# A change to a kernel

A Trainium2 kernel in Tile. Each change is traced through the code before it is run; then its result is given, and at the end why.

## The inputs

From the reference program:

~~~python
D_MODEL = 1024
BATCH = 1
SEQ = 512
DEPTH = 2
CTX_LEN = 256
GRID_W = 64
N_MOD = 6
RMS_EPS = 1e-6
NEG_INF = -1e30
D_POOL = D_MODEL // 2
POOL_WINDOWS = (2, 4, 8, 16)
D_POOL_GROUP = D_POOL // len(POOL_WINDOWS)
NA_HEAD_DIM = 64
D_NA = D_MODEL - D_POOL
NA_HEADS = D_NA // NA_HEAD_DIM
WIN_R = 8
WIN_C = 16
D_IN_EVEN = D_POOL + 3 * D_NA
RW_HEAD = 64
RW_HEADS = D_MODEL // RW_HEAD
DECAY_LORA = 64
AAA_LORA = 64
GATE_LORA = 128
GN_EPS = 64e-5
D_FF = 4 * D_MODEL
DEPTH_2 = 1
MLA_HEADS = 8
MLA_NOPE = 64
MLA_ROPE = 32
MLA_V = 64
MLA_Q_LORA = 512
MLA_KV_LORA = 256
DIL_HEADS = 8
DIL_HEAD_DIM = 64
DIL_PATTERNS = ((128, 1), (512, 4), (2048, 16))
DIL_WIDTH = DIL_HEADS * DIL_HEAD_DIM
MIX_WIDTH = MLA_HEADS * MLA_V + DIL_WIDTH
IN_COLS = MLA_Q_LORA + MLA_KV_LORA + MLA_ROPE + 3 * DIL_WIDTH
D_FF_2 = 2816
CONV_WIDTH = 3
ROPE_THETA = 10000.0
EPS = 1e-6
Q_BLOCK = 128
NEG_INF_2 = -1e30
_drawn_inputs = setup_inputs
def setup_inputs(seed=0):
    out = dict(first_inputs(seed))
    for name, value in second_inputs(seed + 1).items():
        if name != "x":
            out[name + "_2"] = value
    return out
def setup_inputs(seed=0):
    import zlib
    import numpy as np
    out = dict(_drawn_inputs(seed))
    spreads = {}
    factors = {'ev_rpb': 8.0,
     'rw_w1': 8.0,
     'rw_w2': 8.0,
     'rw_a0': 4.463,
     'rw_a1': 5.624,
     'rw_a2': 5.61,
     'rw_kk': 3.672,
     'rw_lnb': 8.0,
     'b_ada_2': 3.474,
     'g_mix_norm_2': 8.0,
     'g_q_lat_2': 8.0,
     'g_kv_lat_2': 8.0,
     'g_mla_q_nope_2': 8.0,
     'g_mla_q_pe_2': 8.0,
     'g_mla_k_nope_2': 8.0,
     'g_mla_k_pe_2': 8.0,
     'g_dil_q_2': 8.0,
     'g_dil_k_2': 8.0,
     'g_ffn_norm_2': 4.488,
     'b_conv_2': 8.0}
    for name, (base, spread) in spreads.items():
        noise = np.random.default_rng([zlib.crc32(name.encode()), seed]).standard_normal(out[name].shape)
        drawn = base * np.exp(spread * noise) if base else spread * noise
        out[name] = jnp.asarray(drawn.astype(out[name].dtype))
    for name, factor in factors.items():
        out[name] = (out[name] * factor).astype(out[name].dtype)
    return out
~~~

## The kernel

This version passes the check below. Parts that the changes do not touch are left out, as marked.

~~~python
import itertools
import math
from contextlib import ExitStack
import numpy as np
import concourse.bass as bass
import concourse.tile as tile
from concourse import mybir
F32 = mybir.dt.float32
F32R = mybir.dt.float32r
BF16 = mybir.dt.bfloat16
I32 = mybir.dt.int32
AF = mybir.ActivationFunctionType
ALU = mybir.AluOpType
AX = mybir.AxisListType
PSUM = bass.MemoryType.PSUM
DRAM = bass.MemoryType.DRAM
NX, NC_, D = 512, 256, 1024
NT = NX + NC_
NEG = -1e30
WSTART = (0, 8, 24, 32)
CH = 64
def _units(w, kb, cw):
    k, m = w.shape
    assert k == kb * 128 and m % cw == 0
    a = w.reshape(kb, 128, m // cw, cw).transpose(2, 1, 0, 3)
    return np.ascontiguousarray(a).reshape(m // cw, 128, kb * cw)
def _ada_units(w):
    a = w.reshape(2, 4, 128, 24, 256).transpose(3, 0, 2, 1, 4)
    return np.ascontiguousarray(a).reshape(24, 2, 128, 1024)
def _colv(v):
    return np.ascontiguousarray(np.asarray(v, np.float32).reshape(-1, 128).T)
COLS = {}
# ... lines 33 to 46 left out
NCOLS = _cols_layout()
CST = {}
def _consts():
# ... lines 50 to 67 left out
        tt = np.arange(64)
# ... lines 69 to 80 left out
    blk = np.concatenate([strict, incl], 1)
    parts["mscan"] = np.concatenate([blk, blk], 0)
    parts["mdiag"] = np.tile(strict[:32, :32], (4, 1))
# ... lines 84 to 110 left out
CST_ARR = _consts()
# ... lines 112 to 130 left out
    def put(name, arr):
        o, n = COLS[name]
        assert arr.shape == (128, n), (name, arr.shape)
        cols[:, o:o + n] = arr
# ... lines 135 to 209 left out
class Split:
    def __init__(self, pool, groups, tag="h", kb=8):
        self.t = {}
        for g, v, n, o in groups:
            self.t[g] = [pool.tile([128, kb, n], F32R, name=f"{tag}_{g}{p}", tag=f"{tag}_{g}{p}") for p in ("hi", "lo")]
    def tok(self, part, g):
        return self.t[g[0]][part][:, :, g[3] % NX:g[3] % NX + g[2]]
    def __call__(self, k, g):
        return [self.t[g[0]][p][:, k, g[3] % NX:g[3] % NX + g[2]] for p in (0, 1)]
class Prog:
    def __init__(self, tc, ins, out, dbg=None, stages=(0, 1, 2)):
        self.tc, self.nc, self.i, self.out, self.dbg = tc, tc.nc, ins, out, dbg
        self.stages = stages
        self.side = None
    def tap(self, name, ap):
        if self.dbg is not None and name in self.dbg:
            self.nc.sync.dma_start(self.dbg[name], ap)
    def col(self, name, j=0, n=1):
        o, k = COLS[name]
        return self.cols[:, o + j:o + j + n]
    def cst(self, name):
        o, n = CST[name]
        return self.cstt[:, o:o + n]
    def pt(self, tag, shape=(128, 512)):
        return self.psp[tag].tile(list(shape), F32, name=tag, tag=tag)
    def wload(self, src, n, queue=None):
        raw = self.wrp.tile([128, 2048], F32, name="wr", tag="wr")
        (queue or self.nc.sync).dma_start(raw[:, :n], src)
        return raw
    def wsplit(self, src, n=2048, eng=None):
        nc = self.nc
        raw = self.wload(src, n)
        hi = self.wsp.tile([128, 2048], F32R, name="wh", tag="wh")
        lo = self.wsp.tile([128, 2048], F32R, name="wl", tag="wl")
        nc.scalar.copy(hi[:, :n], raw[:, :n])
        (eng or nc.vector).tensor_tensor(lo[:, :n], raw[:, :n], hi[:, :n], ALU.subtract)
        return hi, lo
    def mm3(self, out, lhs, rhs, first=True, last=True):
        mm = self.nc.tensor.matmul
        mm(out, lhs[0], rhs[0], start=first, stop=False)
        mm(out, lhs[0], rhs[1], start=False, stop=False)
        return mm(out, lhs[1], rhs[0], start=False, stop=last)
    def split_sb(self, hi, lo, src):
        self.nc.scalar.copy(hi, src)
        self.nc.vector.tensor_tensor(lo, src, hi, ALU.subtract)
    def rsqrt_small(self, v, n, g=""):
        nc = self.nc
        r = self.small.tile([128, n], F32, name="rs_r", tag=f"rs_r{g}")
        t = self.small.tile([128, n], F32, name="rs_t", tag=f"rs_t{g}")
        nc.scalar.activation(t, v, AF.Sqrt)
        nc.vector.reciprocal(r, t)
        nc.vector.tensor_tensor(t, r, r, ALU.mult)
        nc.vector.tensor_tensor(t, t, v, ALU.mult)
        nc.vector.tensor_scalar(t, t, -0.5, 1.5, ALU.mult, ALU.add)
        nc.vector.tensor_tensor(r, r, t, ALU.mult)
        return r
    def bcast(self, r, n, bc=None, ng=1, rb=None):
        nc = self.nc
        nt = n // 128
        rb = rb or self.tmp.tile([128, 4, 128], F32, name="rb", tag="t")
        nc.vector.tensor_copy(rb[:, :nt, :].rearrange("p t (g k) -> p t g k", g=ng),
                              r.rearrange("p (t g) -> p t g", g=ng).unsqueeze(3).to_broadcast([128, nt, ng, 128 // ng]))
        bc = self.pt("st") if bc is None else bc
        for tt in range(nt):
            nc.tensor.matmul(bc[:, tt * 128:(tt + 1) * 128], rb[:, tt, :], self.cst("ident"), start=True, stop=True)
        return bc
    def norms(self):
        self.bp = self.tc.alloc_tile_pool(name=self.uniq("bp"), bufs=3, side="right")
    def uniq(self, name):
        self.nuniq = getattr(self, "nuniq", 0) + 1
        return f"{name}{self.nuniq}"
    def gt(self, g, tag="t", bufs=None):
        return self.bp.tile([128, 256], F32, name=tag, tag=f"{tag}{g}", bufs=bufs)
    def rms_bc(self, blocks, g, eps=1e-6):
        nc = self.nc
        ps = self.pt(f"s{g}")
# ... lines 286 to 291 left out
        for tt in range(2):
            nc.tensor.transpose(ps[:, 256 + tt * 128:384 + tt * 128], acc[:, tt * 128:(tt + 1) * 128], self.cst("ident"))
        v = self.small.tile([128, 2], F32, name="rms_v", tag=f"rms_v{g}")
# ... lines 295 to 297 left out
        return self.bcast(r, 256, ps, rb=self.gt(g).rearrange("p (t k) -> p t k", t=2))
    def modulate(self, blocks, g, bc, acol, scol, hi, lo, f32=None):
        nc = self.nc
        for i, b in enumerate(blocks):
# ... lines 302 to 310 left out
            nc.vector.scalar_tensor_tensor(lo[:, i, :], t, scol(i), hi[:, i, :], ALU.add, ALU.subtract)
    def residual(self, xs, ys, g, bc, gcol):
        nc = self.nc
        for i, (x, y) in enumerate(zip(xs, ys)):
            t = self.gt(g)
            nc.vector.scalar_tensor_tensor(t, y, gcol(i), bc[:, :256], ALU.mult, ALU.mult)
            nc.vector.tensor_tensor(x, x, t, ALU.add)
    def ada_vec(self, wname, bname, vecs, cgs, mod):
# ... lines 319 to 321 left out
        for cg in cgs:
            acc = [self.adap.tile([128, 256], F32, name=f"acc{v}", tag=f"acc{v}", bufs=self.ada_bufs) for v in range(nv)]
            for kq in range(4):
                raw = self.adap.tile([128, 2, 256], F32, name="adaw", tag="adaw", bufs=2)
# ... lines 326 to 338 left out
    def ada_step(self, acc, w, s, first, dve):
# ... lines 340 to 347 left out
        else:
            t = self.adap.tile([128, 256], F32, name="adat", tag="adat", bufs=3)
            nc.scalar.activation(t, w, AF.Copy, scale=s)
            nc.gpsimd.tensor_tensor(acc, acc, t, ALU.add)
    def ada_pool(self, bufs):
        self.ada_bufs = bufs
        self.adap = self.tc.alloc_tile_pool(name=self.uniq("adap"), bufs=2, side="right")
    def ada_sum(self, cg, acc, bname, mod):
        nc = self.nc
        nv = len(acc)
        ps = self.pt(self.adatag)
        for v in range(nv):
            for m in range(2):
                nc.tensor.transpose(ps[:, (m * nv + v) * 128:(m * nv + v + 1) * 128], acc[v][:, m * 128:(m + 1) * 128], self.cst("ident"))
        t = self.small.tile([128, 4], F32, name="ada_t", tag="ada_t")
        nc.vector.tensor_reduce(t[:, :2 * nv], ps[:, :256 * nv].rearrange("p (a b) -> p a b", b=128), AX.X, ALU.add)
        self.ada_bias(t, cg, nv, bname, mod)
    def ada_bias(self, ps, cg, nv, bname, mod):
        self.nc.vector.tensor_tensor(
            mod[:, cg * 2:(cg + 1) * 2, :], ps[:, :2 * nv].rearrange("p (a b) -> p a b", b=nv),
            self.col(bname, cg * 2, 2).unsqueeze(2).to_broadcast([128, 2, nv]), ALU.add)
    def pump(self, bi):
        if self.side is not None:
            with self.tc.issue_after(bi.ins):
                if next(self.side, 0) == 0:
                    self.side = None
    def drain(self):
        if self.side is not None:
            for _ in self.side:
                pass
            self.side = None
    def ada_first(self, act, mod):
# ... lines 380 to 385 left out
        for cg in range(8):
            if cg == 3:
                self.load_x()
            raws.append(room[cg] if cg < 6 else self.wrp.tile([128, 2048], F32, name="wr", tag="wr"))
            nc.sync.dma_start(raws[-1].rearrange("p (h c) -> p h c", h=2), self.i["ada0"][cg].rearrange("h p c -> p h c"))
        nc.sync.dma_start(self.x, self.i["xT"])
        sums = {}
        for cg in range(8):
# ... lines 394 to 404 left out
            acc = [self.adap.tile([128, 256], F32, name="acc", tag=f"acc{cg}{v}", bufs=1) for v in range(2)]
# ... lines 406 to 410 left out
    def run(self):
        tc, nc = self.tc, self.nc
        with ExitStack() as ctx:
            E = ctx.enter_context
            self.const = E(tc.tile_pool(name="const", bufs=1))
            self.small = E(tc.tile_pool(name="small", bufs=3))
# ... lines 417 to 420 left out
            self.dram = E(tc.tile_pool(name="dram", bufs=1, space=DRAM))
            self.cols = c.tile([128, NCOLS], F32, name="cols")
            nc.sync.dma_start(self.cols, self.i["cols"])
            self.cstt = c.tile([128, 128 + 4 + 6 + 64], F32, name="cst")
            nc.gpsimd.dma_start(self.cstt, self.i["cst"][:, :202])
            self.silu = c.tile([128, 3, 8], F32, name="silu")
            nc.scalar.activation(self.silu, self.cols[:, 0:24].rearrange("p (v k) -> p v k", v=3), AF.Silu)
            self.mod = [c.tile([128, 48, 2], F32, name="mod0"), c.tile([128, 48, 2], F32, name="mod1"),
                        c.tile([128, 48, 1], F32, name="mod2")]
# ... lines 430 to 432 left out
    def load_x(self):
        self.xp = self.tc.alloc_tile_pool(name=self.uniq("xp"), bufs=1, side="right")
        self.x = self.xp.tile([128, 8, NX], F32, name="x")
        self.ctx = self.xp.tile([128, 8, NC_], F32, name="ctx")
        self.nc.sync.dma_start(self.ctx, self.i["cT"])
    def psum(self, **bufs):
        for p in reversed(list(self.psp.values())):
            p.release()
        self.psp = {t: self.tc.alloc_tile_pool(name="ps_" + t, bufs=b, space=PSUM) for t, b in bufs.items()}
    def wpools(self, ctx, nr=2, ns=2):
        self.wrp = ctx.enter_context(self.tc.tile_pool(name="wrp", bufs=nr))
        if ns:
            self.wsp = ctx.enter_context(self.tc.tile_pool(name="wsp", bufs=ns))
    def vecs01(self):
        return self.silu[:, 0:2, :].rearrange("p v k -> p k v")
    def groups(self):
        return (("c", 1, NC_, NX), ("x", 0, NX, 0))
    def halves(self, groups):
        return tuple((g, v, 256, o + h) for g, v, n, o in groups for h in range(0, n, 256))
    def stream(self, g):
        _, v, n, o = g
        return [self.ctx[:, i, :] if v else self.x[:, i, o:o + n] for i in range(8)]
    def pair_order(self, a, fine):
        first, rest = fine[0], fine[1:]
        if len(fine) == 2:
            return [(a, fine[0]), (a + 1, fine[0]), (a, fine[1]), (a + 1, fine[1])]
        return [(a, first), (a + 1, first)] + [(u, g) for u in (a, a + 1) for g in rest]
    def ngcol(self, layer, i):
        return lambda j: self.col("ng", (layer * 4 + i) * 8 + j)
    def make_cols(self, layer, gname, part, idx, add1):
        nc = self.nc
        mod = self.mod[layer]
        nv = mod.shape[2]
        t = self.const.tile([128, 8, nv], F32, name=f"mc{layer}_{part}_{idx}")
        g = gname.unsqueeze(2).to_broadcast([128, 8, nv])
        m = mod[:, part * 8:(part + 1) * 8, :]
        if add1:
            nc.vector.scalar_tensor_tensor(t, m, 1.0, g, ALU.add, ALU.mult)
        else:
            nc.vector.tensor_tensor(t, m, g, ALU.mult)
        return t
    def layer0(self):
        tc, nc = self.tc, self.nc
        with ExitStack() as ctx:
            E = ctx.enter_context
            self.wpools(ctx)
            act = E(tc.tile_pool(name="l0act", bufs=1))
            ap = tc.alloc_tile_pool(name="l0att", bufs=1)
            kv = tc.alloc_tile_pool(name="l0kv", bufs=1)
# ... lines 482 to 498 left out
            yp = tc.alloc_tile_pool(name="l0y", bufs=1, side="right")
            y = yp.tile([128, 8, NT], F32, name="y", tag="y")
# ... lines 501 to 521 left out
        def finish(g):
            gi, v = fine.index(g), g[1]
            if g[0] not in h:
                h[g[0]] = Split(act, [q for q in groups if q[0] == g[0]])
            hs = h[g[0]]
            self.modulate(self.stream(g), gi, bcs.pop(g), lambda i: A2[:, i, v:v + 1],
                          lambda i: self.mod[layer][:, 24 + i, v:v + 1], hs.tok(0, g), hs.tok(1, g))
# ... lines 529 to 548 left out
    def mlp(self, layer, h, y, groups):
# ... lines 550 to 555 left out
        with ExitStack() as ctx:
            hp = ctx.enter_context(tc.tile_pool(name="hid", bufs=3))
            tp = ctx.enter_context(tc.tile_pool(name="hidt", bufs=2))
            fine = self.halves(groups)
            for j in range(8):
                fs = [[hp.tile([128, 2, nt], F32R, name=f) for f in ("fh", "fl")] for u in range(2)]
                w = {}
                for u, g in self.pair_order(0, fine) if j == 0 else [(u, g) for u in range(2) for g in groups]:
# ... lines 564 to 566 left out
                    for m in range(2):
# ... lines 568 to 573 left out
                        r = tp.tile([128, 512], F32, name="relu")
# ... lines 575 to 606 left out
    def even_mixer(self, act, ap, kv, h):
        tc, nc = self.tc, self.nc
        vd = self.dram.tile([NX, 512], F32, name="v_rows")
        ahl = [ap.tile([128, 4, NT], F32R, name=n) for n in ("a_hi", "a_lo")]
        qP = kv.tile([128, 4, NT], F32, name="qP")
        kT = kv.tile([128, 4, NT], F32, name="kT")
        vctx = kv.tile([128, 2, 512], F32, name="vctx")
        groups = self.groups()
        def cols(ps, w, m, g):
            _, v, n, o = g
            for k in range(8):
                s = slice(k * 256 + m * 128, k * 256 + (m + 1) * 128)
                bi = self.mm3(ps[:, :n], (w[0][:, s], w[1][:, s]), h(k, g), k == 0, k == 7)
            return bi
# ... lines 621 to 634 left out
        with ExitStack() as ctx:
            E = ctx.enter_context
            p1 = E(tc.tile_pool(name="ev1", bufs=2))
            p2 = E(tc.tile_pool(name="ev2", bufs=2))
            pp = E(tc.tile_pool(name="ev", bufs=1))
            po = pp.tile([128, 4, NT], F32, name="po")
            poolw = pp.tile([128, 512], F32, name="poolw", bufs=1)
            nc.gpsimd.dma_start(poolw, self.i["poolw"])
            for u in (6, 7):
                w = self.wsplit(self.i["evin"][u])
                c0 = (u - 6) * 256
                for tt in range(6):
# ... lines 647 to 653 left out
                    if tt < 4:
                        vs = p1.tile([128, 256], F32, name="vs", tag="psum_w")
# ... lines 656 to 675 left out
            def pooling():
                for u in (0, 1):
                    w = self.wsplit(self.i["evin"][u])
                    for m in range(2):
                        pss = [self.pt("mm") for g in groups]
                        for k in range(8):
                            s = slice(k * 256 + m * 128, k * 256 + (m + 1) * 128)
                            for ps, g in zip(pss, groups):
                                self.mm3(ps[:, :g[2]], (w[0][:, s], w[1][:, s]), h(k, g), k == 0, k == 7)
                            yield
                        for ps, g in zip(pss, groups):
                            self.pool_group(p1, u * 2 + m, ps, g[2], g[3], poolw, po)
# ... lines 688 to 702 left out
    def pool_group(self, p2, gi, ps, n, o, poolw, po):
        nc = self.nc
        W = n + 16
        up = p2.tile([128, NX + 16], F32, name="up", tag="up", bufs=1)
# ... lines 707 to 710 left out
        for i in range(gi + 1):
            nxt = p2.tile([128, NX + 16], F32, name="psum_w", tag="psum_w")
# ... lines 713 to 716 left out
        t = p2.tile([128, NX + 16], F32, name="pool_t", tag="psum_w")
# ... lines 718 to 722 left out
        ps = self.pt("st")
        nc.tensor.matmul(ps[:, :n], poolw[:, gi * 128:(gi + 1) * 128], t[:, :n], start=True, stop=True)
        nc.scalar.activation(po[:, gi, o:o + n], ps[:, :n], AF.Copy, scale=self.col("psc", gi))
    def attend(self, p2, qt, b, qP, kT, vd, vctx, chi, clo):
        nc = self.nc
        O = self.pt("st")
        if b is not None:
            ws = WSTART[b]
            vwin = p2.tile([128, 2, 512], F32, name="vwin", tag="vwin")
            for r in range(8):
                nc.sync.dma_start(vwin[(r % 4) * 32:(r % 4) * 32 + 32, r // 4, :], vd[r * 64 + ws:r * 64 + ws + 32, :])
        for hb in range(4):
            if b is not None:
                nab = p2.tile([128, 2, 256], F32, name="nab", tag="nab")
                nc.sync.dma_start(nab, self.i["nab"][b][:, hb * 512:(hb + 1) * 512].rearrange("p (h k) -> p h k", h=2))
            es = []
            for hh in range(2):
                r = slice(hh * 64, hh * 64 + 64)
                S = self.pt("a")
                e = p2.tile([128, 512], F32, name="e", tag="e", bufs=3)
                m = p2.tile([128, 4], F32, name="m", tag="m", bufs=4)
# ... lines 744 to 776 left out
    def pv(self, pool, out, es, vs):
# ... lines 778 to 780 left out
        for e in es:
# ... lines 782 to 784 left out
            pT = pool.tile([128, 512], F32, name="pT", tag="pT", bufs=3)
# ... lines 786 to 791 left out
    def layer1(self, bcs):
        tc, nc = self.tc, self.nc
        dt = lambda n, shape: self.dram.tile(shape, F32, name=n)
        self.b0, self.b1 = dt("b0", [16, 128, NT]), dt("b1", [16, 128, NT])
# ... lines 796 to 800 left out
        with ExitStack() as ctx:
            E = ctx.enter_context
            with ExitStack() as ctx2:
                self.wpools(ctx2)
                A1 = self.make_cols(1, self.col("ng", 32, 8), 1, 0, True)
                self.features(ctx2, A1, bcs)
                nc.sync.dma_start(xd, self.x)
                self.xp.release()
            self.psum(a=3, f=1, b0=1, b1=1, y=2)
            with ExitStack() as ctx2:
                self.scan(ctx2)
            self.psum(mm=4, s0=1, s1=1, s2=1, b=1)
            self.adatag = "b"
        self.xp = tc.alloc_tile_pool(name="xp", bufs=1)
        self.x = self.xp.tile([128, 8, NX], F32, name="x")
        nc.sync.dma_start(self.x, xd)
        gr = (("x", 0, NX, 0),)
        with ExitStack() as ctx:
            E = ctx.enter_context
            self.wpools(ctx)
            self.norms()
            act = E(tc.tile_pool(name="l1act", bufs=1))
            zp = E(tc.tile_pool(name="l1z", bufs=3))
            cat = Split(act, gr, "cat")
            y = act.tile([128, 8, NX], F32, name="y")
            for i in range(8):
                z = zp.tile([128, NX], F32, name="z")
# ... lines 828 to 836 left out
    def features(self, ctx, A1, bcs):
        tc, nc = self.tc, self.nc
        E = ctx.enter_context
        hp = E(tc.tile_pool(name="l1h", bufs=1))
        hx, hc = hp.tile([128, 8, NX + 2], F32, name="hx"), hp.tile([128, 8, NC_ + 2], F32, name="hc")
        xx, xc = hp.tile([128, 8, NX], F32, name="xx"), hp.tile([128, 8, NC_], F32, name="xc")
# ... lines 843 to 859 left out
        self.psum(mm=4, st=3, a=1)
        self.tmp = E(tc.tile_pool(name="tmp", bufs=3))
        hp = E(tc.tile_pool(name="l1m", bufs=1))
        p2 = E(tc.tile_pool(name="l1f", bufs=2))
        def mix(j, groups):
            hi = hp.tile([128, 8, NT], F32R, name="mixh", tag="mixh")
            lo = hp.tile([128, 8, NT], F32R, name="mixl", tag="mixl")
            for i in range(8):
                for g, v, n, o in groups:
                    h, d = (hc, xc) if g == "c" else (hx, xx)
                    t = self.tmp.tile([128, 512], F32, name="mix_t", tag="t")
                    nc.vector.scalar_tensor_tensor(t[:, :n], d[:, i, :], self.col("mu", j * 8 + i), h[:, i, 1:n + 1], ALU.mult, ALU.add)
                    self.split_sb(hi[:, i, o:o + n], lo[:, i, o:o + n], t[:, :n])
            return hi, lo
        both, xo = self.groups(), (("x", 0, NX, 0),)
        def lora(j, u, groups, evac):
            hi, lo = mix(j, groups)
            w = self.wsplit(self.i["lora1"][u], 1024)
            for g, v, n, o in groups:
                ps = self.pt("mm")
                for k in range(8):
                    s = slice(k * 128, (k + 1) * 128)
                    self.mm3(ps[:, :n], (w[0][:, s], w[1][:, s]), (hi[:, k, o:o + n], lo[:, k, o:o + n]), k == 0, k == 7)
                evac(g, n, ps)
        def evac_dir(dst, func):
            def f(g, n, ps):
                o = 0 if g == "c" else NC_
                nc.scalar.activation(dst[0:64, o:o + n], ps[0:64, :n], func)
                nc.scalar.activation(dst[64:128, o:o + n][:, ::-1], ps[64:128, :n], func)
            return f
        def split(t, n):
            hi, lo = (hp.tile([128, NT], F32R, name=k, tag=k) for k in ("lr_hi", "lr_lo"))
            self.split_sb(hi[:, :n], lo[:, :n], t[:, :n])
            return hi, lo
        def lora2(wname, t, bias, dst, sigmoid):
            hi, lo = split(t, NT)
            w = self.wsplit(self.i[wname])
            for h in range(16):
                s = slice(h * 128, (h + 1) * 128)
                u = p2.tile([128, NT], F32, name="lr_out", tag=("kblk", "kkblk", "rev")[h % 3])
# ... lines 900 to 906 left out
        hw = hp.tile([128, 2, 16], F32, name="hw")
        nc.vector.tensor_scalar(hw[:, 0, :], self.col("w0", 0, 16), 0.5, None, ALU.mult)
        nc.vector.tensor_scalar(hw[:, 1, :], self.col("a0", 0, 16), 0.5, None, ALU.mult)
        cmat = hp.tile([128, 128], F32, name="cmat")
        o, n = CST["cmat"]
        nc.gpsimd.dma_start(cmat, self.i["cst"][:, o:o + n])
        def hidden():
            return p2.tile([128, NT], F32, name="lr", tag="rev")
# ... lines 915 to 921 left out
        def evac_g(g, n, ps):
            nc.scalar.activation(t[:, :NX], ps, AF.Tanh, scale=0.5)
            nc.vector.tensor_scalar(t[:, :NX], t[:, :NX], 0.5, 0.5, ALU.mult, ALU.add)
# ... lines 925 to 927 left out
        for b in range(8):
# ... lines 929 to 931 left out
            u = p2.tile([128, NT], F32, name="g_out", tag=("kblk", "kkblk", "rev")[b % 3])
            nc.scalar.copy(u[:, :NX], ps)
            nc.sync.dma_start(self.gd[s, :], u[:, :NX])
        def rev(src, n, b, fwd, bwd):
            r = p2.tile([128, NT], F32, name="rev", tag="rev")
            if n == NT:
                nc.gpsimd.tensor_copy(r[:, 0:NC_][:, ::-1], src[:, 0:NC_])
                nc.gpsimd.tensor_copy(r[:, NC_:NT][:, ::-1], src[:, NC_:NT])
            else:
                nc.gpsimd.tensor_copy(r[:, 0:n][:, ::-1], src)
            nc.sync.dma_start(fwd[2 * b:2 * b + 2, 0:64, :], src)
            nc.sync.dma_start(bwd[2 * b:2 * b + 2, 64:128, :], r[:, :n])
# ... lines 944 to 956 left out
        def evac_k(b, pss):
            t = p2.tile([128, NT], F32, name="kblk", tag="kblk")
            kk = p2.tile([128, NT], F32, name="kkblk", tag="kkblk")
            kc = self.col("kk", b)
            ss = self.pt("st")
            for i, (ps, o, n) in enumerate(((pss[0], 0, NC_), (pss[1], NC_, NX))):
                nc.scalar.copy(t[:, o:o + n], ps[:, :n])
                sq = self.tmp.tile([128, 512], F32, name="sq", tag="t")
# ... lines 965 to 968 left out
            v = self.small.tile([128, 12], F32, name="kkv", tag="kkv")
# ... lines 970 to 977 left out
        def evac_v(b, pss):
            t = p2.tile([128, NT], F32, name="vblk", tag="kblk")
# ... lines 980 to 982 left out
            r = p2.tile([128, NT], F32, name="rev", tag="rev")
            nc.gpsimd.tensor_copy(r[:, 0:NC_][:, ::-1], t[:, 0:NC_])
            nc.gpsimd.tensor_copy(r[:, NC_:NT][:, ::-1], t[:, NC_:NT])
            for d, src in enumerate((t, r)):
                vt = p2.tile([128, 6, 128], F32, name="vtb", tag="kkblk")
# ... lines 988 to 994 left out
        def evac_r(b, pss):
            t = p2.tile([128, NT], F32, name="rblk", tag="kblk")
            nc.scalar.copy(t[:, :NX], pss[0])
            rev(t[:, :NX], NX, b, self.rd, self.rd)
        proj(0, "wr", xo, evac_r)
    def scan(self, ctx):
        tc, nc = self.tc, self.nc
        E = ctx.enter_context
        self.tmp = E(tc.tile_pool(name="tmp", bufs=3))
        cp = E(tc.tile_pool(name="sc_c", bufs=1))
        fp = E(tc.tile_pool(name="sc_f", bufs=1))
        f2 = E(tc.tile_pool(name="sc_f2", bufs=2))
        hp = E(tc.tile_pool(name="sc_h", bufs=4))
        sp = E(tc.tile_pool(name="sc_s", bufs=1))
        s2 = E(tc.tile_pool(name="sc_s2", bufs=2))
        zp = E(tc.tile_pool(name="sc_z", bufs=2))
        def const(name):
            o, n = CST[name]
            t = cp.tile([128, n], F32, name="c_" + name)
            nc.gpsimd.dma_start(t, self.i["cst"][:, o:o + n])
            return t
        mscan, mdiag = const("mscan"), const("mdiag")
        mreset = cp.tile([128, NT], BF16, name="mreset")
        nc.vector.memset(mreset, 1.0)
        nc.vector.memset(mreset[:, ::CH], 0.0)
        P = cp.tile([128, NT // CH, 1 + CH], F32, name="P")
        nc.vector.memset(P[:, :, 0:1], 1.0)
        T = cp.tile([128, 24, 64], F32, name="T")
        for q in (0, 2):
            nc.gpsimd.memset(T[q * 32:q * 32 + 32, :, 32:64], 0.0)
        al = cp.tile([128, 2, 16], F32, name="al")
        be = cp.tile([128, 2, 16], F32, name="be")
        ka = self.col("ka", 0, 16)
        for slot in range(2):
            rb, rk_ = (slice(0, 64), slice(64, 128)) if slot == 0 else (slice(64, 128), slice(0, 64))
            nc.vector.memset(al[rb, slot, :], -0.5)
            nc.vector.memset(be[rb, slot, :], -0.5)
            nc.vector.tensor_scalar(al[rk_, slot, :], ka[rk_], 0.5, None, ALU.mult)
            nc.vector.tensor_scalar(be[rk_, slot, :], ka[rk_], -0.5, 1.0, ALU.mult, ALU.add)
        for blk in range(8):
            self.scan_block(blk, mscan, mreset, mdiag, P, T, al, be, fp, f2, hp, sp, s2, zp)
    def scan_block(self, blk, mscan, mreset, mdiag, P, T, al, be, fp, f2, hp, sp, s2, zp):
        nc = self.nc
        C0 = math.exp(-0.5)
        NP = NT // CH
        ident = self.cst("ident")
        rows = slice(blk * 128, (blk + 1) * 128)
        cb = f"b{blk % 2}"
        Ld = sp.tile([128, 32, 64], F32, name="Ld", tag="Ld", bufs=2)
        nc.gpsimd.memset(Ld[:, 24:, :], 0.0)
        vb = f2.tile([128, NX], F32, name="vb", tag="vb", bufs=3)
        nc.sync.dma_start(vb, self.vd[rows, :])
        rk = f2.tile([128, 2, 64], F32, name="rk", tag="rk")
        nc.gpsimd.tensor_copy(rk, self.col("rk", blk * 2, 2).unsqueeze(2).to_broadcast([128, 2, 64]))
        dr = (slice(0, 64), slice(64, 128))
        PC = s2.tile([128, 2, NP], F32, name="PC", tag="PC", bufs=3)
        heads = []
        for hd in range(2):
            h = blk * 2 + hd
            def load(name, n, src):
                t = fp.tile([128, n], F32, name=name, tag=name)
                nc.sync.dma_start(t, src[h])
                return t
            base0, base1, rd = load("base0", NT, self.b0), load("base1", NT, self.b1), load("rdup", NX, self.rd)
            s, ta = load("sg", NT, self.sd), load("ta", NT, self.td)
            cs = fp.tile([128, NT], F32, name="cs", tag="cs")
# ... lines 1061 to 1065 left out
            f0 = fp.tile([128, NT], F32, name="f0", tag="sg")
# ... lines 1067 to 1071 left out
            for g in range(3):
                t = fp.tile([128, 4, 2, CH], F32, name="bk", tag="bk", bufs=6)
# ... lines 1074 to 1078 left out
            for g in range(3):
                G = hp.tile([128, 7 if g else 4, 4, CH], F32, name="G", tag=f"G{g > 0}", bufs=12 if g else 5)
                gs = slice(g * 256, (g + 1) * 256)
                for d, kk in enumerate((base0, base1)):
                    nc.vector.tensor_tensor(G[dr[d], d], v3(kk[dr[d], gs]), P[dr[d], g * 4:(g + 1) * 4, :CH], ALU.mult)
                if g:
                    nc.vector.tensor_tensor(G[:, 6], v3(rd[:, (g - 1) * 256:g * 256]), P[:, g * 4:(g + 1) * 4, 1:], ALU.mult)
                Gs.append(G)
            pr = fp.tile([128, NX], F32, name="prod", tag="cs")
            nc.vector.tensor_tensor(pr[0:64, :], rd[0:64, :], ta[0:64, NC_:], ALU.mult)
            nc.vector.tensor_tensor(pr[64:128, :][:, ::-1], rd[64:128, :], f0[64:128, NC_:], ALU.mult)
            bon = self.pt("f")
            vr = slice(hd * 64, hd * 64 + 64)
            nc.tensor.matmul(bon[vr, :], rk[:, hd, :], pr, start=True, stop=True)
            nc.vector.tensor_tensor(vb[vr, :], vb[vr, :], bon[vr, :], ALU.mult)
            heads.append((Gs, bk))
        def products(g, hd):
            Gs, bk = heads[hd]
            p0, na, G = g * 4, 2 if g else 1, Gs[g]
            pss = [self.pt("a").rearrange("p (c a t) -> p c a t", c=4, a=2) for d in range(2)]
# ... lines 1099 to 1112 left out
            nc.gpsimd.tensor_tensor(bg, bg, PC[:, hd, p0:p0 + 4].unsqueeze(2).to_broadcast([128, 4, 128]), ALU.mult)
        def turn(g, hd):
            Gs, bk = heads[hd]
            pt = self.pt("a")
            for c in range(4):
                nc.tensor.transpose(pt[:, c * 128:(c + 1) * 128], bk[g][:, c].rearrange("p a t -> p (a t)"), ident)
            nc.scalar.copy(Gs[g][:, 2:4].rearrange("p d c k -> p c d k"), pt.rearrange("p (c d k) -> p c d k", c=4, d=2))
# ... lines 1120 to 1125 left out
        M = sp.tile([128, 32, 32], F32, name="M")
        tmp = sp.tile([128, 32 * 32], F32, name="Mt", tag="Mt")
# ... lines 1128 to 1136 left out
        Tt = Ld[:, :, :32]
        Dd = sp.tile([128, 32, 32], F32, name="Dd", tag="Mt")
        nc.vector.transpose(Tt.rearrange("p u t -> p t u"), M)
        nc.vector.transpose(Dd.rearrange("p u s -> p s u"), M.rearrange("p t s -> p s t"))
        for q in range(4):
            r = slice(q * 32, q * 32 + 32)
            c0 = (q % 2) * 32
            nc.scalar.copy(T[r, :, c0:c0 + 32], Dd[r, :24, :])
        for hd in range(2):
            fps = self.pt(cb)
            for p in range(NP):
                for d in range(2):
                    a, b = d * 64, d * 64 + 32
                    nc.tensor.matmul(fps[b:b + 32, p * 32:(p + 1) * 32], Ld[a:a + 32, hd * NP + p, 32:64], Dd[a:a + 32, hd * NP + p, :],
                                     start=True, stop=True)
            Fs = M.rearrange("p a b -> p (a b)")[:, hd * NP * 32:(hd + 1) * NP * 32]
            for d in range(2):
                b = d * 64 + 32
                nc.scalar.copy(Fs[b:b + 32, :], fps[b:b + 32, :NP * 32])
            tps = self.pt(cb)
            for p in range(NP):
                for d in range(2):
                    a, b = d * 64, d * 64 + 32
                    nc.tensor.matmul(tps[b:b + 32, p * 32:(p + 1) * 32], Tt[b:b + 32, hd * NP + p, :], Fs[b:b + 32, p * 32:(p + 1) * 32],
                                     start=True, stop=True)
            for d in range(2):
                b = d * 64 + 32
                nc.scalar.copy(T[b:b + 32, hd * NP:(hd + 1) * NP, 0:32], tps[b:b + 32, :NP * 32].rearrange("p (c k) -> p c k", k=32))
        def fold(g):
            n = 2 if g else 1
            for hd in range(2):
                G = heads[hd][0][g]
                pp = self.pt(cb).rearrange("p (c a k) -> p c a k", c=4, a=2)
                for c in range(4):
                    for d in range(2):
                        nc.tensor.matmul(pp[dr[d], c, :n, :], T[dr[d], hd * NP + g * 4 + c, :],
                                         G[dr[d], 2 + d:6 + d:2, c, :] if g else G[dr[d], 2 + d, c, :].unsqueeze(1), start=True, stop=True)
                for d in range(2):
                    o = G[dr[d], 2 + d:6 + d:2] if g else G[dr[d], 2 + d].unsqueeze(1)
                    nc.scalar.copy(o.rearrange("p a c k -> p c a k"), pp[dr[d], :, :n, :])
        Y = (self.pt("y"), self.pt("y"))
        ZU = [None] * (NP + 1)
        def new_zu(p):
            t = zp.tile([128, 2, 2, 2, 64], F32, name="ZU", tag=f"ZU{blk % 2}")
            if p < NP:
                for d in range(2):
                    r = slice(64, 128) if d == 0 else slice(0, 64)
                    src = self.vt[d, p * CH:(p + 1) * CH, rows]
                    nc.sync.dma_start(t[r, d].rearrange("p z h k -> p z (h k)"), src.unsqueeze(1).to_broadcast([64, 2, 128]))
            return t
# ... lines 1187 to 1189 left out
        fold(0)
        for p in range(NP):
            if p + 1 < NP:
                ZU[p + 1] = new_zu(p + 1)
            zu, g, c = ZU[p], p // 4, p % 4
            ps = self.pt(cb)
            h3 = lambda o: ps[:, o:o + 128].rearrange("p (h k) -> p h k", h=2)
            x3, z3 = h3(0), h3(128)
            for hd in range(2):
                for d in range(2):
                    nc.tensor.matmul(x3[dr[d], hd, :], heads[hd][0][g][:, d, c, :], zu[:, d, 0, hd, :], start=True, stop=True)
            nc.scalar.copy(zu[dr[0], 0, 1], x3[dr[0]])
            nc.vector.tensor_copy(zu[dr[1], 1, 1], x3[dr[1]])
            if p + 1 < NP:
                zd = s2.tile([128, 2, 64], F32, name="zdec", tag=f"zdec{blk % 2}", bufs=1)
                for d in range(2):
                    nc.gpsimd.tensor_tensor(zd[dr[d]], zu[dr[d], d, 0], PC[dr[d], :, p].unsqueeze(2).to_broadcast([64, 2, 64]), ALU.mult)
            if p + 1 < NP:
                for hd in range(2):
                    for d in range(2):
                        nc.tensor.matmul(z3[dr[d], hd, :], heads[hd][0][g][:, 2 + d, c, :], zu[:, d, 1, hd, :], start=True, stop=True)
                for d in range(2):
                    nc.vector.tensor_tensor(ZU[p + 1][dr[d], d, 0], zd[dr[d]], z3[dr[d]], ALU.add)
            if p >= 4:
                yc = slice((p - 4) * 64, (p - 3) * 64)
                for hd in range(2):
                    for d in range(2):
                        nc.tensor.matmul(Y[d][dr[hd], yc], zu[dr[d], d, 0, hd, :], heads[hd][0][g][dr[d], 6, c, :], start=True, stop=False)
                for d in range(2):
                    for hd in range(2):
                        nc.tensor.matmul(Y[d][dr[hd], yc], zu[:, d, 1, hd, :], heads[hd][0][g][:, 4 + d, c, :], start=False, stop=True)
            if p in (1, 5):
                fold(g + 1)
        y = self.tmp.tile([128, NX], F32, name="ysb", tag="t")
        nc.scalar.copy(y, Y[0])
        nc.vector.tensor_tensor(y, y, Y[1][:, ::-1], ALU.add)
        if blk == 0:
            self.tap("ysum0", y)
        sq = self.tmp.tile([128, 512], F32, name="sq", tag="t")
        nc.scalar.activation(sq, y, AF.Square)
        ss = self.pt(cb)
        for tt in range(4):
            nc.tensor.matmul(ss[:, tt * 2:tt * 2 + 2], sq[:, tt * 128:(tt + 1) * 128], self.cst("sel64"), start=True, stop=True)
        v = self.small.tile([128, 8], F32, name="gnv", tag="gnv")
        nc.vector.tensor_scalar(v, ss[:, :8], 64e-5, None, ALU.add)
        r = self.rsqrt_small(v, 8)
        bc = self.bcast(r, NX, self.pt(cb), ng=2)
        nc.vector.scalar_tensor_tensor(y, y, self.col("lng", blk), bc, ALU.mult, ALU.mult)
        nc.vector.scalar_tensor_tensor(y, y, self.col("lnb", blk), vb, ALU.add, ALU.add)
        g = f2.tile([128, NX], F32, name="g", tag="g", bufs=1)
        nc.sync.dma_start(g, self.gd[rows, :])
        nc.vector.tensor_tensor(y, y, g, ALU.mult)
        nc.sync.dma_start(self.zd[rows, :], y)
    def dense(self, ps, n, w, stride, off, act, o=0):
        hi, lo = act
        k1 = hi.shape[1]
        for k in range(k1):
            s = slice(k * stride + off, k * stride + off + 128)
            self.mm3(ps[:, :n], (w[0][:, s], w[1][:, s]), (hi[:, k, o:o + n], lo[:, k, o:o + n]), k == 0, k == k1 - 1)
    def rope_tables(self, p, t2, which):
        nc = self.nc
        ang = t2.tile([128, NX], F32, name="ang", tag="ang")
        k = t2.tile([128, NX], F32, name="angk", tag="angk")
# ... lines 1253 to 1264 left out
        sin = p.tile([128, NX], F32, name="sin" + which)
        cos = p.tile([128, NX], F32, name="cos" + which)
# ... lines 1267 to 1273 left out
    def head_norm(self, t2, ps, sel, gcol, dst, rows=slice(0, 128)):
        nc = self.nc
        t = t2.tile([128, NX], F32, name="hn_t", tag="hn_t")
        nc.scalar.copy(t, ps)
        sq = self.tmp.tile([128, 512], F32, name="sq", tag="t")
        nc.scalar.activation(sq, ps, AF.Square)
        ss = self.pt("st")
        for tt in range(4):
            nc.tensor.matmul(ss[:, tt * 2:tt * 2 + 2], sq[:, tt * 128:(tt + 1) * 128], sel, start=True, stop=True)
        v = self.small.tile([128, 8], F32, name="hnv", tag="gnv")
        nc.vector.tensor_scalar(v, ss[:, :8], 1e-6, None, ALU.add)
        bc = self.bcast(self.rsqrt_small(v, 8), NX, ng=2)
        nc.vector.scalar_tensor_tensor(dst[rows], t[rows], gcol[rows], bc[rows], ALU.mult, ALU.mult)
    def rope(self, t2, q, rot, cos, sin, dst, rows=slice(0, 128)):
        nc = self.nc
        ps = self.pt("a")
        nc.tensor.matmul(ps, rot, q, start=True, stop=True)
        t = t2.tile([128, NX], F32, name="rope_t", tag="hn_t")
        nc.vector.tensor_tensor(t[rows], ps[rows], sin[rows], ALU.mult)
        nc.vector.tensor_tensor(q[rows], q[rows], cos[rows], ALU.mult)
        nc.vector.tensor_tensor(dst[rows], q[rows], t[rows], ALU.add)
    def stage2(self, bcs):
# ... lines 1296 to 1298 left out
        with ExitStack() as ctx:
            E = ctx.enter_context
            p = E(tc.tile_pool(name="s2a", bufs=1))
            QD, KD = p.tile([128, 4, NX], F32, name="QD"), p.tile([128, 4, NX], F32, name="KD")
            vdt = p.tile([128, 4, 512], F32, name="vdt")
            ctx1 = ctx.enter_context(ExitStack())
            p1 = ctx1.enter_context(tc.tile_pool(name="s2a1", bufs=1))
            qlh, qll = p1.tile([128, 4, NX], F32R, name="qlh"), p1.tile([128, 4, NX], F32R, name="qll")
            kvh, kvl = p1.tile([128, 2, NX], F32R, name="kvh"), p1.tile([128, 2, NX], F32R, name="kvl")
            kpe = p1.tile([128, NX], F32, name="kpe")
            self.ropec = {}
            for n in ("rotd", "rotm", "invfd", "invfm", "sgnd", "sgnm"):
                o, k = CST[n]
                t = p1.tile([128, k], F32, name="c_" + n)
                nc.gpsimd.dma_start(t, self.i["cst"][:, o:o + k])
                self.ropec[n] = t
            sc = p1.tile([128, 2], F32, name="scg")
            nc.vector.tensor_scalar(sc[:, 0:1], self.col("gq"), 96.0 ** -0.5, None, ALU.mult)
            nc.vector.tensor_scalar(sc[:, 1:2], self.col("gdq"), 0.125, None, ALU.mult)
            with ExitStack() as ctx2:
                E2 = ctx2.enter_context
                self.wpools(ctx2)
                self.tmp = E2(tc.tile_pool(name="tmp", bufs=3))
                t2 = E2(tc.tile_pool(name="s2t", bufs=2))
                h1 = E2(tc.tile_pool(name="s2h", bufs=1))
                A1 = self.make_cols(2, self.col("gmix", 0, 8), 1, 0, True)
                pi = t2.tile([128, NX], I32, name="posi", tag="hn_t")
                nc.gpsimd.dma_start(pi, self.i["pos"].to_broadcast([128, NX]))
                self.posf = h1.tile([128, NX], F32, name="posf")
# ... lines 1328 to 1330 left out
                hi = h1.tile([128, 8, NX], F32R, name="h_hi")
                lo = h1.tile([128, 8, NX], F32R, name="h_lo")
# ... lines 1333 to 1338 left out
                lat = h1.tile([128, 6, NX], F32, name="lat")
# ... lines 1340 to 1344 left out
                for u in range(9):
# ... lines 1346 to 1354 left out
                    for m in range(2):
# ... lines 1356 to 1360 left out
                        else:
                            isq = b < 10
                            qn = t2.tile([128, NX], F32, name="qn", tag="qn")
# ... lines 1364 to 1373 left out
            pb = E(tc.tile_pool(name="s2b", bufs=1, side="right"))
            Q, K = pb.tile([128, 8, NX], F32, name="Q"), pb.tile([128, 8, NX], F32, name="K")
            vm = pb.tile([128, 4, 512], F32, name="vm")
            with ExitStack() as ctx2:
                E2 = ctx2.enter_context
                self.wpools(ctx2)
                self.tmp = E2(tc.tile_pool(name="tmp", bufs=3))
                t2 = E2(tc.tile_pool(name="s2t", bufs=2))
# ... lines 1382 to 1394 left out
                for u in range(2):
                    w = self.wsplit(self.i["wqb"][u])
                    for m in range(4):
                        ps = self.pt("mm")
                        self.dense(ps, NX, w, 512, m * 128, (qlh, qll))
                        qn = t2.tile([128, NX], F32, name="qn", tag="qn")
# ... lines 1401 to 1403 left out
            with ExitStack() as ctx2:
                E2 = ctx2.enter_context
                act = E2(tc.tile_pool(name="s2act", bufs=1))
                chi, clo = act.tile([128, 8, NX], F32R, name="c_hi"), act.tile([128, 8, NX], F32R, name="c_lo")
                with ExitStack() as ctx3:
                    t2 = ctx3.enter_context(tc.tile_pool(name="s2at", bufs=2))
                    t1 = ctx3.enter_context(tc.tile_pool(name="s2am", bufs=1))
                    self.psum(mm=2, st=2, a=2, b=2)
                    masks = []
                    for n in ("mcaus", "mdil"):
                        o, k = CST[n]
                        t = t1.tile([128, k], F32, name="c_" + n)
# ... lines 1416 to 1430 left out
        self.psum(mm=6, s0=1, s1=1)
        with ExitStack() as ctx:
            E = ctx.enter_context
            self.wpools(ctx)
            self.norms()
            p = E(tc.tile_pool(name="s2f", bufs=1))
            A2 = self.make_cols(2, self.col("gffn", 0, 8), 4, 1, True)
            hi, lo = p.tile([128, 8, NX], F32R, name="h_hi"), p.tile([128, 8, NX], F32R, name="h_lo")
            y = p.tile([128, 8, NX], F32, name="y")
# ... lines 1440 to 1444 left out
            hp = E(tc.tile_pool(name="s2hid", bufs=14))
            t2 = E(tc.tile_pool(name="s2ft", bufs=2))
            for half in range(2):
                hid = []
                for m in range(half * 11, half * 11 + 11):
                    w = self.wsplit(self.i["wup"][m])
                    uv = []
                    for gv in range(2):
# ... lines 1453 to 1455 left out
                        t = t2.tile([128, NX], F32, name="conv", tag=f"conv{gv}")
# ... lines 1457 to 1463 left out
                    fh, fl = hp.tile([128, NX], F32R, name="fh"), hp.tile([128, NX], F32R, name="fl")
# ... lines 1465 to 1478 left out
    def cst_selm(self, p):
        o, n = CST["selm"]
        self.selm = p.tile([128, n], F32, name="c_selm")
        self.nc.gpsimd.dma_start(self.selm, self.i["cst"][:, o:o + n])
        return self.selm
    def causal(self, t2, i, kind, mask, Q, K, vm, QD, KD, vdt, chi, clo):
# ... lines 1485 to 1487 left out
        O = self.pt("st")
        v = vm if kind == 0 else vdt
        for hb in range(4):
            es = []
            for h in (hb * 2, hb * 2 + 1):
                S = self.pt("a")
# ... lines 1494 to 1498 left out
                s = t2.tile([128, 512], F32, name="s", tag="s", bufs=3)
                m = t2.tile([128, 4], F32, name="m", tag="m", bufs=4)
# ... lines 1501 to 1509 left out
_OUT = ((8, 128, NX), "float32")
def kernel(**inputs):
    import concourse.bacc as bacc
    from concourse.bass_utils import run_bass_kernel_spmd
    arrays = prep(inputs)
    nc = bacc.Bacc("TRN2", target_bir_lowering=False, num_devices=1)
    ins = {k: nc.dram_tensor(f"in_{k}_dram", v.shape, mybir.dt.from_np(v.dtype), kind="ExternalInput").ap() for k, v in arrays.items()}
    out = nc.dram_tensor("out_0_dram", _OUT[0], F32, kind="ExternalOutput").ap()
    with tile.TileContext(nc, schedule_with_timeline_sim=True) as tc:
        Prog(tc, ins, out).run()
    r = run_bass_kernel_spmd(nc, [{f"in_{k}_dram": v for k, v in arrays.items()}], core_ids=[0])
    y = r.results[0]["out_0_dram"].reshape(D, NX)
    return np.ascontiguousarray(y.T).reshape(1, NX, D)
~~~

## The check

Each version is built for the chip and then run in the instruction-level simulator with its race detector on. The run must end, and the outputs must be finite and agree with the reference within bounds. A version can fail by a data race, a semaphore race, a deadlock, NaN or inf, wrong values, a read of memory that it has not written, or a refusal by the build. The simulator fills memory that was never written with NaN and refuses most reads of bytes that still belong to an earlier tile. Tile gives a tile its slot at its first write; tiles of one tag take their slots in the order in which the code first writes them, while other ready work may be reordered; a deadlock over slots is found when the kernel is built.

## Change 1, to the kernel above

~~~diff
--- before.py
+++ after.py
@@ -806,7 +806,7 @@
                 self.features(ctx2, A1, bcs)
                 nc.sync.dma_start(xd, self.x)
                 self.xp.release()
-            self.psum(a=3, f=1, b0=1, b1=1, y=2)
+            self.psum(b0=1, b1=1, a=2, f=1, y=3)
             with ExitStack() as ctx2:
                 self.scan(ctx2)
             self.psum(mm=4, s0=1, s1=1, s2=1, b=1)
@@ -1039,7 +1039,6 @@
         NP = NT // CH
         ident = self.cst("ident")
         rows = slice(blk * 128, (blk + 1) * 128)
-        cb = f"b{blk % 2}"
         Ld = sp.tile([128, 32, 64], F32, name="Ld", tag="Ld", bufs=2)
         nc.gpsimd.memset(Ld[:, 24:, :], 0.0)
         vb = f2.tile([128, NX], F32, name="vb", tag="vb", bufs=3)
@@ -1087,7 +1086,7 @@
             pr = fp.tile([128, NX], F32, name="prod", tag="cs")
             nc.vector.tensor_tensor(pr[0:64, :], rd[0:64, :], ta[0:64, NC_:], ALU.mult)
             nc.vector.tensor_tensor(pr[64:128, :][:, ::-1], rd[64:128, :], f0[64:128, NC_:], ALU.mult)
-            bon = self.pt("f")
+            bon = self.pt("a")
             vr = slice(hd * 64, hd * 64 + 64)
             nc.tensor.matmul(bon[vr, :], rk[:, hd, :], pr, start=True, stop=True)
             nc.vector.tensor_tensor(vb[vr, :], vb[vr, :], bon[vr, :], ALU.mult)
@@ -1143,21 +1142,21 @@
             c0 = (q % 2) * 32
             nc.scalar.copy(T[r, :, c0:c0 + 32], Dd[r, :24, :])
         for hd in range(2):
-            fps = self.pt(cb)
+            fps = self.pt("f")
             for p in range(NP):
                 for d in range(2):
                     a, b = d * 64, d * 64 + 32
                     nc.tensor.matmul(fps[b:b + 32, p * 32:(p + 1) * 32], Ld[a:a + 32, hd * NP + p, 32:64], Dd[a:a + 32, hd * NP + p, :],
                                      start=True, stop=True)
-            Fs = M.rearrange("p a b -> p (a b)")[:, hd * NP * 32:(hd + 1) * NP * 32]
+            Fs = Ld[:, hd * NP:(hd + 1) * NP, 32:64]
             for d in range(2):
                 b = d * 64 + 32
-                nc.scalar.copy(Fs[b:b + 32, :], fps[b:b + 32, :NP * 32])
-            tps = self.pt(cb)
+                nc.scalar.copy(Fs[b:b + 32], fps[b:b + 32, :NP * 32].rearrange("p (c k) -> p c k", k=32))
+            tps = self.pt("f")
             for p in range(NP):
                 for d in range(2):
                     a, b = d * 64, d * 64 + 32
-                    nc.tensor.matmul(tps[b:b + 32, p * 32:(p + 1) * 32], Tt[b:b + 32, hd * NP + p, :], Fs[b:b + 32, p * 32:(p + 1) * 32],
+                    nc.tensor.matmul(tps[b:b + 32, p * 32:(p + 1) * 32], Tt[b:b + 32, hd * NP + p, :], Fs[b:b + 32, p, :],
                                      start=True, stop=True)
             for d in range(2):
                 b = d * 64 + 32
@@ -1166,7 +1165,7 @@
             n = 2 if g else 1
             for hd in range(2):
                 G = heads[hd][0][g]
-                pp = self.pt(cb).rearrange("p (c a k) -> p c a k", c=4, a=2)
+                pp = self.pt("f").rearrange("p (c a k) -> p c a k", c=4, a=2)
                 for c in range(4):
                     for d in range(2):
                         nc.tensor.matmul(pp[dr[d], c, :n, :], T[dr[d], hd * NP + g * 4 + c, :],
@@ -1174,7 +1173,7 @@
                 for d in range(2):
                     o = G[dr[d], 2 + d:6 + d:2] if g else G[dr[d], 2 + d].unsqueeze(1)
                     nc.scalar.copy(o.rearrange("p a c k -> p c a k"), pp[dr[d], :, :n, :])
-        Y = (self.pt("y"), self.pt("y"))
+        Y = [self.pt("y") for d in range(2)]
         ZU = [None] * (NP + 1)
         def new_zu(p):
             t = zp.tile([128, 2, 2, 2, 64], F32, name="ZU", tag=f"ZU{blk % 2}")
@@ -1187,12 +1186,13 @@
         ZU[0] = new_zu(0)
         for d in range(2):
             nc.gpsimd.memset(ZU[0][d * 64:d * 64 + 64, d, 0], 0.0)
-        fold(0)
+        for g in range(3):
+            fold(g)
         for p in range(NP):
             if p + 1 < NP:
                 ZU[p + 1] = new_zu(p + 1)
             zu, g, c = ZU[p], p // 4, p % 4
-            ps = self.pt(cb)
+            ps = self.pt(f"b{blk % 2}")
             h3 = lambda o: ps[:, o:o + 128].rearrange("p (h k) -> p h k", h=2)
             x3, z3 = h3(0), h3(128)
             for hd in range(2):
@@ -1218,8 +1218,6 @@
                 for d in range(2):
                     for hd in range(2):
                         nc.tensor.matmul(Y[d][dr[hd], yc], zu[:, d, 1, hd, :], heads[hd][0][g][:, 4 + d, c, :], start=False, stop=True)
-            if p in (1, 5):
-                fold(g + 1)
         y = self.tmp.tile([128, NX], F32, name="ysb", tag="t")
         nc.scalar.copy(y, Y[0])
         nc.vector.tensor_tensor(y, y, Y[1][:, ::-1], ALU.add)
@@ -1227,13 +1225,12 @@
             self.tap("ysum0", y)
         sq = self.tmp.tile([128, 512], F32, name="sq", tag="t")
         nc.scalar.activation(sq, y, AF.Square)
-        ss = self.pt(cb)
         for tt in range(4):
-            nc.tensor.matmul(ss[:, tt * 2:tt * 2 + 2], sq[:, tt * 128:(tt + 1) * 128], self.cst("sel64"), start=True, stop=True)
+            nc.tensor.matmul(Y[0][:, tt * 2:tt * 2 + 2], sq[:, tt * 128:(tt + 1) * 128], self.cst("sel64"), start=True, stop=True)
         v = self.small.tile([128, 8], F32, name="gnv", tag="gnv")
-        nc.vector.tensor_scalar(v, ss[:, :8], 64e-5, None, ALU.add)
+        nc.vector.tensor_scalar(v, Y[0][:, :8], 64e-5, None, ALU.add)
         r = self.rsqrt_small(v, 8)
-        bc = self.bcast(r, NX, self.pt(cb), ng=2)
+        bc = self.bcast(r, NX, Y[1], ng=2)
         nc.vector.scalar_tensor_tensor(y, y, self.col("lng", blk), bc, ALU.mult, ALU.mult)
         nc.vector.scalar_tensor_tensor(y, y, self.col("lnb", blk), vb, ALU.add, ALU.add)
         g = f2.tile([128, NX], F32, name="g", tag="g", bufs=1)
~~~

### Trace

1. The hunks in order.
   - `layer1`: the scan's PSUM pools become b0=1, b1=1, a=2, f=1, y=3.
   - `scan_block`: the name `cb` is removed.
   - `bon` moves from tag `f` to `a`.
   - `fps` and `tps` move from `b0`/`b1` to `f`. `Fs` moves from M to `Ld[:, hd*NP:(hd+1)*NP, 32:64]`, with a 3-D copy and 3-D reads.
   - `pp` in `fold` moves to `f`.
   - `Y` is a list of two `y` tiles.
   - All three folds run before the p loop, and the calls at p = 1 and 5 go.
   - `ps` names its tag directly.
   - `ss` becomes `Y[0]`, and the bcast target becomes `Y[1]`.

2. Bank count. Before: 3+1+1+1+2 = 8. After: 1+1+2+1+3 = 8. `pt` gives [128,512] F32, which is 2 KiB, one bank each. `psum` releases the old pools with `reversed(...)` of the dict it built, so the new order b0, b1, a, f, y still unwinds last-in first-out. The following mm=4, s0, s1, s2, b is 8. The count closes.

3. Does any use of `cb` survive? The printed uses are `fps`, `tps`, `pp`, `ps`, `ss` and the bcast argument; all six are rewritten. Parts of `products` and the stretches 1120-1125 and 1128-1136 are left out, so a use there cannot be excluded or asserted. The keys `b0` and `b1` still exist for `f"b{blk % 2}"`.

4. Tag `a` with two slots. Could `products` hold more than it can get? It takes `pss = [... for d in range(2)]`, two tiles, exactly the slots. `turn` takes one. `bon` takes one per head and is released after `nc.vector.tensor_tensor(vb[vr, :], vb[vr, :], bon[vr, :], ALU.mult)`. First writes for a block run bon(hd0), bon(hd1), then the products and turns. Bon's reader needs only vb and bon, so its release waits on nothing from a later `a` tile. A third simultaneous `a` tile would need to be in the left-out part of `products`; no printed line takes one. The multiply reads only rows `vr`, which its matmul wrote, so no stale row of the new slot is read.

5. Tag `f` with one slot. hd=0: `fps` receives 24 matmuls (12 p, 2 d), columns 0:384, rows 32:64 and 96:128. ScalarE copies both row groups into Fs, which ends fps. `tps` may then take the bank; its matmuls need Fs anyway. Its two copies into T end it. hd=1 repeats this. Each tile is fully evacuated before the next first write in code order, and no `f` tile needs a later one to be released. `fold` uses one `pp` per head: eight matmuls, two copies, end. Six of them follow each other. This serialises work but forms no cycle.

6. Does the new Fs overwrite bytes still needed? Ld is [128,32,64] F32, with slot [p, u, 0:64].
   - Fs writes rows 32:64 and 96:128, units hd*12 to hd*12+11, columns 32:64.
   - The F matmuls read `Ld[a:a + 32, hd * NP + p, 32:64]` with a = 0, 64: rows 0:32 and 64:96. The partitions are disjoint.
   - The second product reads `Tt[b:b + 32, ...]`, where Tt is columns 0:32: disjoint columns.
   - For hd=0 units 0..11 are written while hd=1 still reads units 12..23: disjoint too.
   - Whatever `products` left in rows b, columns 32:64 has no printed reader after the two transposes from M. The left-out 1128-1136, which form M, stand before this write in code order, and Tile orders a write after earlier reads of the same tile. The overwrite closes.

7. Shapes and starts. `Fs[b:b + 32]` is [32,12,32]; `fps[b:b+32, :384].rearrange("p (c k) -> p c k", k=32)` is [32,12,32]. `Fs[b:b + 32, p, :]` is [32,32] F32, starting on the same partition as `Tt[b:b+32]`, so both operands share row tile 32 or 96 and the output starts at b too. For p=0, 6, 11 the columns are 0:32, 192:224, 352:384. They agree with the copy. ScalarE reads PSUM and writes SBUF, which is legal. Ld's lifetime already ran to `tps` through Tt, and it has two slots.

8. Row tiles and bank collisions. The Trainium skill's PSUM page says two TensorE writes from different row tiles of one tiling mode into one bank × quadrant collide. In fps, row tile 0 goes to quadrant 1 and row tile 64 to quadrant 3. In tps, tile 32 goes to quadrant 1 and tile 96 to quadrant 3. In pp, rows 0:64 go to partitions 0:64 and rows 64:128 to 64:128. Quadrants are distinct within each tile, and between tiles the evacuation separates the writes.

9. Are G's raw blocks ready for `fold(1)` and `fold(2)` at the earlier place? `turn` writes `Gs[g][:, 2:4]`. The diff context shows new_zu(0) and the two-step memset immediately before the folds, which accounts for 1187-1189; so products and turns for all g are called earlier, before the inversion. The old p=1 and p=5 positions held no producer between. T is complete for both heads: units 0..23 are copied before the folds, and fold(2) reads hd*12 + 8..11, at most unit 23.

10. Does a step need an unfolded G? Step p reads only g = p//4, folded in the old order by then: fold(1) at p=1 before p=4, fold(2) at p=5 before p=8. The fold touches blocks 2+d and, for g≥1, 4+d, once each in both versions. No double fold appears. Steps 0..3 use g=0 only.

11. Y slots. Block 0 takes y slots 0 and 1, block 1's Y[0] slot 2, and its Y[1] waits until a block 0 tile ends. Block 0's tail depends on nothing in block 1. Could the tail of block b wait on itself? Its two tiles are already allocated, so no new slot is asked for. Closed.

12. Reuse of Y[0]. `nc.scalar.copy(y, Y[0])` reads it before the sel64 matmuls, and sq depends on y anyway. Four matmuls write columns 0:2 to 6:8 over 128 rows, each start and stop. `first_mm` clears the bank's bits, not data, and each overwrites its own columns, so old sums are not added. `Y[0][:, :8]` reads exactly those eight.

13. Reuse of Y[1]. Its reversed read feeds y, which feeds sq, v, r and rb. The bcast matmuls write 0:128 through 384:512, start=True, so the whole bank is fresh. `bc = self.pt("st") if bc is None else bc` never asks for `st`, which this pool set lacks. The scalar_tensor_tensor has one PSUM input. ScalarE on Y[0] and VectorE on Y[1] are in separate banks.

14. `ps` on b0/b1: x3 columns 0:128 and z3 128:256, single complete groups; one slot, released each p. `x3` is copied before z3's matmul needs zu[:, d, 1]. Unaffected by the fold leaving that bank.

15. Weighing. No printed line gives a fault. The riskiest new access is Fs inside Ld; the F matmul's rows `a:a + 32` against Fs rows `b:b + 32`, with M already transposed into Tt and Dd, close it. The residual risk is a hidden `cb` or a third `a` tile. The forecast is that the version passes.

Verdict before the run: it passes the check (chance of passing: 90 in 100).

### Result

The version passed the check.

## Why change 1 passed

A near version failed with a data race:

~~~text
PsumBankConflict: PSUM bank conflict (core 0): PE WRITE(y_14069) and the earlier PE WRITE(y_14069) both use PSUM bank 6, partitions 0-31, and nothing orders them: the earlier instruction is PE instruction #7161 and engine PE is only synchronized with PE instructions through #7160. PSUM collision: two Tensor Engine matmuls from different row tiles (stationary operands at SBUF partitions 0 and 64, tiling mode 64x64) write the same PSUM bank quadrant (partitions 0-63 and 0-63) without ordering. The PE array runs different row tiles of one tiling mode concurrently; on trn2 this is NRT error 1004 (PSUM_COLLISION) at 4 or more fp32 columns per matmul and silently wrong sums at 1-2 columns.
[cut]
~~~

From that version to this one (the hunks that bear on the fault; 5 others are left out):

~~~diff
--- before.py
+++ after.py
@@ -1175,5 +1174,5 @@
                     o = G[dr[d], 2 + d:6 + d:2] if g else G[dr[d], 2 + d].unsqueeze(1)
                     nc.scalar.copy(o.rearrange("p a c k -> p c a k"), pp[dr[d], :, :n, :])
-        Y = self.pt("y")
+        Y = [self.pt("y") for d in range(2)]
         ZU = [None] * (NP + 1)
         def new_zu(p):
@@ -1213,14 +1212,14 @@
                     nc.vector.tensor_tensor(ZU[p + 1][dr[d], d, 0], zd[dr[d]], z3[dr[d]], ALU.add)
             if p >= 4:
-                yc = slice((p - 4) * 64, (p - 3) * 64), slice((11 - p) * 64, (12 - p) * 64)
-                tk = slice(None), slice(None, None, -1)
+                yc = slice((p - 4) * 64, (p - 3) * 64)
                 for hd in range(2):
                     for d in range(2):
-                        nc.tensor.matmul(Y[dr[hd], yc[d]], zu[dr[d], d, 0, hd, :], heads[hd][0][g][dr[d], 6, c, tk[d]], start=p == 4 and d == 0, stop=False)
+                        nc.tensor.matmul(Y[d][dr[hd], yc], zu[dr[d], d, 0, hd, :], heads[hd][0][g][dr[d], 6, c, :], start=True, stop=False)
                 for d in range(2):
                     for hd in range(2):
-                        nc.tensor.matmul(Y[dr[hd], yc[d]], zu[:, d, 1, hd, :], heads[hd][0][g][:, 4 + d, c, tk[d]], start=False, stop=p == NP - 1 and d == 1)
+                        nc.tensor.matmul(Y[d][dr[hd], yc], zu[:, d, 1, hd, :], heads[hd][0][g][:, 4 + d, c, :], start=False, stop=True)
         y = self.tmp.tile([128, NX], F32, name="ysb", tag="t")
-        nc.scalar.copy(y, Y)
+        nc.scalar.copy(y, Y[0])
+        nc.vector.tensor_tensor(y, y, Y[1][:, ::-1], ALU.add)
         if blk == 0:
             self.tap("ysum0", y)
~~~

The place most easily broken is the output sum `Y`. For one `hd`, the two `d` matmuls take `zu[dr[d], d, 0, hd, :]` as stationary operand, at partitions 0 and 64, and both write the partitions `dr[hd]`. The line that keeps them apart is `Y[d][dr[hd], yc]`, with `Y = [self.pt("y") for d in range(2)]`: each row tile has its own one-bank tile. The kernel before the change had the same protection through its two-tile tuple.

The near version has one `Y = self.pt("y")`. Both directions write it, `Y[dr[hd], yc[d]]`, at different columns: 0:64 and 448:512 at p = 4. The message names row tiles at 0 and 64, mode 64x64, both on partitions 0-63 of bank 6, and the earlier write as PE instruction #7161, while PE is synchronized with PE instructions only through #7160. That fits the hd = 0 pair; the trip of p is not named, p = 4 is likely.

The rule is in the message and the PSUM skill page: different row tiles of one tiling mode must not write one bank × quadrant together, and disjoint columns do not help.

The separate banks also let each `start=True` clear no bits of the other direction's open sum. The later K=128 matmuls `zu[:, d, 1, hd, :]` use all rows. Chip behaviour: not run.

The trace in hindsight. Steps 5, 6 and 7 close the new `Fs` and the single `f` slot, and the pass agrees. Step 8 states the deciding rule but applies it to `fps`, `tps` and `pp`; the accumulating `Y` matmuls, whose two row tiles share `dr[hd]`, are missing, and steps 11 to 13 check only the slots and the reuse of `Y`. Step 15 therefore names `Fs` as the riskiest access, and the `Y[d]` split is never used as a reason against the row-tile conflict. Steps 3 and 4 rest on left-out lines for a hidden `cb` or a third `a` tile, and step 9 infers the earlier calls of `products` and `turn`; the result settles the first two doubts and supports the third.

To carry over. When a change touches how PSUM accumulators are allocated or reused, list for every matmul into them the stationary operand's start partition and the output's bank and quadrants. Two row tiles of one tiling mode need separate banks or quadrants, or an ordering; disjoint columns are not enough.
